# A change to a kernel

A Trainium2 kernel in raw Bass. Each change is traced through the code before it is run; then its result is given, and at the end why.

## The inputs

From the reference program:

~~~python
D_MODEL = 1024
BATCH = 1
SEQ = 256
DEPTH = 4
N_MIXERS = 3
N_A = (DEPTH + 2) // 3
N_B = (DEPTH + 1) // 3
N_C = DEPTH // 3
CONV_WIDTH = 3
RET_HEADS = 4
RET_DK = D_MODEL // RET_HEADS
RET_DV = 2 * RET_DK
RET_VDIM = RET_HEADS * RET_DV
RET_CHUNK = 128
ROPE_BASE = 10000.0
SGU_HALF = 3 * D_MODEL
SGU_GROUPS = 4
SGU_GD = SGU_HALF // SGU_GROUPS
SGU_CHUNK = 128
N_EXPERTS = 16
N_GROUPS = 4
EXPERTS_PER_GROUP = N_EXPERTS // N_GROUPS
TOP_K = 2
D_EXPERT = D_MODEL // 2
PLE_DIM = 256
ALPHA = (2 * DEPTH) ** 0.25
BETA = (8 * DEPTH) ** -0.25
LN_EPS = 1e-5
kernel_name = "hybrid_conv_retention_sgu_moe_deepnorm"
_drawn_inputs = setup_inputs
def setup_inputs(seed: int = 0) -> dict:
    key = jax.random.key(seed)
    ks = jax.random.split(key, 24)
    def nrm(k, shape, scale):
        return jax.random.normal(k, shape, jnp.float32) * scale
    return {
        "x": nrm(ks[0], (BATCH, SEQ, D_MODEL), 1.0),
        "p": nrm(ks[1], (DEPTH, BATCH, SEQ, PLE_DIM), 1.0),
        "a_w_in": nrm(ks[2], (N_A, D_MODEL, 3 * D_MODEL), D_MODEL ** -0.5),
        "a_conv_w": nrm(ks[3], (N_A, CONV_WIDTH, D_MODEL), CONV_WIDTH ** -0.5),
        "a_w_out": nrm(ks[4], (N_A, D_MODEL, D_MODEL), D_MODEL ** -0.5 * BETA),
        "b_w_in": nrm(ks[5], (N_B, D_MODEL, 2 * D_MODEL + 2 * RET_VDIM), D_MODEL ** -0.5),
        "b_w_out": nrm(ks[6], (N_B, RET_VDIM, D_MODEL), RET_VDIM ** -0.5 * BETA),
        "c_w_in": nrm(ks[7], (N_C, D_MODEL, 2 * SGU_HALF), D_MODEL ** -0.5),
        "c_ln_g": 1.0 + nrm(ks[8], (N_C, SGU_HALF), 0.02),
        "c_ln_b": nrm(ks[9], (N_C, SGU_HALF), 0.02),
        "c_w_s": nrm(ks[10], (N_C, SGU_GROUPS, SGU_CHUNK, SGU_CHUNK), 0.5 * SGU_CHUNK ** -0.5),
        "c_b_s": 1.0 + nrm(ks[11], (N_C, SGU_GROUPS, SGU_CHUNK), 0.1),
        "c_w_out": nrm(ks[12], (N_C, SGU_HALF, D_MODEL), SGU_HALF ** -0.5 * BETA),
        "router_w": nrm(ks[13], (D_MODEL, N_EXPERTS), D_MODEL ** -0.5),
        "router_b": nrm(ks[14], (N_EXPERTS,), 0.01),
        "moe_w_gate": nrm(ks[15], (DEPTH, N_EXPERTS, D_MODEL, D_EXPERT), D_MODEL ** -0.5),
        "moe_w_up": nrm(ks[16], (DEPTH, N_EXPERTS, D_MODEL, D_EXPERT), D_MODEL ** -0.5),
        "moe_w_down": nrm(ks[17], (DEPTH, N_EXPERTS, D_EXPERT, D_MODEL), D_EXPERT ** -0.5 * BETA),
        "ln_g": 1.0 + nrm(ks[18], (DEPTH, 2, D_MODEL), 0.02),
        "ln_b": nrm(ks[19], (DEPTH, 2, D_MODEL), 0.02),
        "ple_w_proj": nrm(ks[20], (DEPTH, PLE_DIM, D_MODEL), PLE_DIM ** -0.5),
        "ple_w_gate": nrm(ks[21], (DEPTH, D_MODEL, D_MODEL), D_MODEL ** -0.5),
        "ple_b_gate": nrm(ks[22], (DEPTH, D_MODEL), 0.02),
    }
def setup_inputs(seed=0):
    import zlib
    import numpy as np
    out = dict(_drawn_inputs(seed))
    spreads = {}
    factors = {'c_ln_g': 26.394, 'c_ln_b': 22.346, 'ple_b_gate': 3.499}
    for name, (base, spread) in spreads.items():
        noise = np.random.default_rng([zlib.crc32(name.encode()), seed]).standard_normal(out[name].shape)
        drawn = base * np.exp(spread * noise) if base else spread * noise
        out[name] = __import__('jax').numpy.asarray(drawn.astype(out[name].dtype))
    for name, factor in factors.items():
        out[name] = (out[name] * factor).astype(out[name].dtype)
    return out
~~~

## The kernel

This version passes the check below. Parts that the changes do not touch are left out, as marked.

~~~python
import numpy as np
import concourse.bass as bass
from concourse import mybir
from collections import namedtuple
from contextlib import ExitStack
P = 128
D = 1024
SEQ = 256
T = SEQ // P
DEPTH = 4
KD = D // P
NB = 512
# ... lines 13 to 17 left out
NE, NG = 16, 4
# ... lines 19 to 22 left out
RING = 6
HIGH = 4
SLOT = 4 * NB
HALF = 64
CAP = HALF // T
PAIRS = NE // 2
# ... lines 29 to 43 left out
    for layer, (first, proj, _) in enumerate(slot_starts()):
# ... lines 45 to 52 left out
def dense_before(n, place_of, skipped=()):
    earlier = [m for m in range(n) if place_of[m] == place_of[n] and m not in skipped]
# ... lines 55 to 59 left out
def expert_stream():
    out = []
    for p in range(PAIRS):
        down = [[(p - 1, "down", 2 * c + a) for a in range(2)] for c in range(2)] if p else [[], []]
        gate, up = [[[(p, part, i)] for i in range(4)] for part in ("gate", "up")]
        if p < PAIRS - 1:
            parts = [*gate, *up[:2], down[0], up[2], down[1], up[3]]
        else:
            parts = [*gate, *up[:3], down[0], up[3], down[1]]
        out += sum(parts, [])
    return out + [(PAIRS - 1, "down", i) for i in range(4)]
STREAM = expert_stream()
AT = {job: k for k, job in enumerate(STREAM)}
ROW = {"gate": 0, "up": 4, "down": 8}
# ... lines 74 to 80 stand in the diff
PICK_IN = (3, 8, 4)
MISC_IN = (2, 7, 7)
OVER_IN = (5, 2, 0)
# ... lines 84 to 87 left out
def expert_places():
    starts, out = slot_starts(), []
    for layer in range(DEPTH):
        n = starts[layer][1]
        raw, high = [("raw", i) for i in range(RING)], [("high", i) for i in range(HIGH)]
        tail = [("high", HIGH_OF[n - 3 + i]) for i in range(3)]
        work, xg, y = [("work", i) for i in range(4)], ("xg", 1), ("y", 0)
        free = [("spare", 0), ("spare", 1), ("norm", 0), ("bias", 0)]
        dense = [raw[4], raw[5], high[0]]
        first = [[*free, *work[:3], *dense, xg, work[3], y],
                 [*free, *dense, *work[:2], xg, *work[2:], y],
# ... lines 99 to 111 stand in the diff
            if k >= EXPERT_SLOTS - len(at_end):
                free = [v for v in at_end if last[v] < EXPERT_SLOTS - len(at_end)]
                free = [v for v in free if k - last[v] > 10] or [min(free, key=last.get)]
                at[k] = free[0]
            else:
                at[k] = min(free, key=last.get)
# ... lines 118 to 123 stand in the diff
    inv = (1.0 / (f(10000.0) ** np.linspace(0.0, 1.0, DK // 2, dtype=f))).astype(f)
    ang = pos[:, None] * inv[None, :]
    rot = np.stack([np.cos(ang), np.sin(ang)], 1).astype(f)
    rot = rot.reshape(T, P, 2, DK // 2).transpose(1, 0, 2, 3).copy()
# ... lines 128 to 136 left out
def lay_out(A):
# ... lines 138 to 143 left out
    for layer in range(DEPTH):
# ... lines 145 to 151 left out
        down = A["moe_w_down"][layer].reshape(PAIRS, 2, 2, 2, P, 2, NB).transpose(0, 5, 2, 4, 3, 1, 6)
# ... lines 153 to 162 left out
def build(nc, A, out):
    F = mybir.dt.float32
    FR = mybir.dt.float32r
# ... lines 166 to 171 left out
    with ctx:
        def sb(name, *shape, dt=F):
            return ctx.enter_context(nc.sbuf_tensor(name, [P, *shape], dt))
        def sem(name):
            return ctx.enter_context(nc.semaphore(name))
        WORK = 18432
        RAW, HI = WORK, WORK + RING * SLOT
        EMB = HI + HIGH * SLOT
# ... lines 180 to 186 stand in the diff
            return nc.alloc_sbuf_tensor_at(name, [P, *shape], dt, offset=arena_at + 4 * offset)
        work, work_r = arena("work", 0, WORK), arena("work_r", 0, WORK, dt=FR)
        raw, w_lo = arena("raw", RAW, RING, SLOT), arena("w_lo", RAW, RING, SLOT, dt=FR)
        w_hi = arena("w_hi", HI, HIGH, SLOT, dt=FR)
# ... lines 191 to 197 stand in the diff
        xg = arena("xg", XT, 2, KD, SEQ)
        x_whole = xg[:, 0, :, :]
        emb = arena("emb", EMB, T, D)
        ln_par = arena("ln_par", NORM, 2, D)
        bgate = arena("bgate", BIAS, D)
        ones = sb("ones", P)
        const = sb("const", A["const"].shape[1])
        widths = [P, P, P, CAP, 16, KD * NE, NE, 6 * KD, SGROUPS]
        ends = [sum(widths[:i + 1]) for i in range(len(widths))]
        parts = [const[:, e - w:e] for e, w in zip(ends, widths)]
        ident, before, causal, slot_no, lower, rw, rb, conv_w, sgu_b = parts
# ... lines 209 to 226 left out
        comb = sb("comb", T, NE)
# ... lines 228 to 233 left out
        psum = ctx.enter_context(nc.psum_tensor("psum", [P, 8, NB], F))
        def view(start, size, pattern, of=work, **dims):
            return of[:, start:start + size].rearrange(pattern, **dims)
# ... lines 237 to 256 left out
        Scratch = namedtuple("Scratch", "x_split pick kept norm y hid hT place pw cmp1 cmp2 sums w_over")
        def scratch_of(kind):
            x_at, P0, Y0, M0 = X_IN[kind], PICK_IN[kind] * SLOT, Y_IN[kind] * SLOT, MISC_IN[kind] * SLOT
            return Scratch(
                x_split=[view(SLOT * i, T * D, "p (t n) -> p t n", of=work_r, t=T) for i in x_at],
                pick=view(P0, T * NE * CAP, "p (t n) -> p t n", of=work_r, t=T),
                kept=[view(P0 + T * NE * CAP + SEQ * i, SEQ, "p n -> p n", of=work_r) for i in range(3)],
                norm=view(P0, 2 * D, "p (a n) -> p a n", a=2),
# ... lines 265 to 288 stand in the diff
        xg_over = xg[:, 0, 0:4, :].rearrange("p j (a n) -> p (j a) n", a=2)
        place_over = xT[0][:, 4, :]
        ple = view(0, T * D, "p (t n) -> p t n", t=T)
        sgu_w = emb[:, 0, 0:512].rearrange("p (g s) -> p g s", g=SGROUPS)
        sgu_wT = emb[:, 0, 512:1024].rearrange("p (g s) -> p g s", g=SGROUPS)
        decay = emb[:, 0, :].rearrange("p (h n) -> p h n", h=HEADS)
        p_in = emb[:, 1, 0:T * PLE].rearrange("p (t n) -> p t n", t=T)
        pT = emb[:, 1, 512:1024].rearrange("p (j n) -> p j n", j=2)
# ... lines 297 to 302 left out
        y_hi, y_ready = sem("y_hi"), sem("y_ready")
# ... lines 304 to 322 left out
        xg_in_psum, xg_ready, x_hi_ready, x_lo_ready = (sem("xg_in_psum"), sem("xg_ready"), sem("x_hi_ready"),
                                                        sem("x_lo_ready"))
        pw_ready, cg_ready = sem("pw_ready"), sem("cg_ready")
        place_in_psum, place_ready, put_done = sem("place_in_psum"), sem("place_ready"), sem("put_done")
        sig_ready, silu_ready, h_ready = sem("sig_ready"), sem("silu_ready"), sem("h_ready")
        ht_in_psum, ht_ready = sem("ht_in_psum"), sem("ht_ready")
        ffn_done = sem("ffn_done")
# ... lines 330 to 365 left out
        def expert_arrivals(L, k):
            place = places[L][k]
# ... lines 368 to 397 left out
        def quads(bank, n=4):
            return psum[:, bank, :].rearrange("p (j n) -> p j n", j=n)
        @block.sync
        def _(sp):
            def load(n):
                at, m = RAW_OF[n], dense_before(n, RAW_OF)
                between = [L for L in range(DEPTH) if m is not None and m < starts[L][2] <= n]
                if between:
                    sp.wait_ge(experts_used, last_use(between[-1], ("raw", at)))
                elif m is not None:
                    sp.wait_ge(weights_used, m + 1)
                sp.dma_start(raw[:, at, :], A["slots"][n]).then_inc(slot_full[at], 16)
            def load_x(t):
                sp.dma_start(x[:, t, :], A["x"][0, t * P:(t + 1) * P, :]).then_inc(s_x[t], 16)
            def wait_place(L, k):
                n = starts[L][1]
                kind, i = places[L][k]
                if places[L][k] in places[L][:k]:
                    before_it = max(j for j in range(k) if places[L][j] == places[L][k])
                    sp.wait_ge(experts_used, EXPERT_SLOTS * L + before_it + 1)
                elif kind == "raw":
                    sp.wait_ge(weights_used, max(m for m in range(n + 1) if RAW_OF[m] == i) + 1)
                elif kind == "high":
                    sp.wait_ge(weights_used, max(m for m in range(n) if HIGH_OF[m] == i) + 1)
# ... lines 422 to 428 stand in the diff
                        sp.wait_ge(x_tile_ready, 6 * L - 2)
                elif kind == "x":
                    sp.wait_ge(x_lo_ready, T * (L + 1))
                elif kind == "xg":
                    sp.wait_ge(weights_used, starts[L][0] + MIXER_SLOTS[L % 3][0])
                elif kind == "emb":
                    sp.wait_ge(weights_used, n + 1)
                elif L % 3 == 0 and (kind, i) in (("y", 0), ("work", 3)):
                    sp.wait_ge(gT_ready[L], 2 * T)
                elif L % 3 == 0:
                    if L:
                        sp.wait_ge(x_tile_ready, 6 * L)
                elif L % 3 == 1 and kind == "y":
                    sp.wait_ge(weights_used, starts[L][0] + 28)
                elif L % 3 == 1:
                    sp.wait_ge(*((o_in_psum, 8) if i < 2 else (oT_in_psum, 8)))
                elif kind == "y":
                    sp.wait_ge(mt_in_psum[L], 12)
                elif i < 2:
                    sp.wait_ge(mt_in_psum[L], 4 * (i + 1))
# ... lines 449 to 457 left out
            for L in range(DEPTH):
# ... lines 459 to 465 left out
                for n in range(n_mixer + (2 if L else 0), n_gate):
# ... lines 467 to 470 left out
                    if n == 5:
                        sp.dma_start(const[:, P:], A["const"][:, P:]).then_inc(s_const, 16)
# ... lines 473 to 475 left out
                    load(n)
                sp.wait_ge(flag_ready, L + 1)
                crowded = sp.value_load(flag[0:1, 0:1], min_val=0, max_val=NE)
# ... lines 479 to 484 stand in the diff
                    def load_rest(r, p):
                        wait_over(sp, L, "tensor", "gate", r, p)
                        load_four(p, 1)
                        wait_over(sp, L, "tensor", "up", r, p)
                        load_four(p, 2)
                    load_four(0, 0)
                    for r in range(ROUNDS):
                        with sp.Fori(0, PAIRS - 1) as p:
                            load_rest(r, p)
                            wait_over(sp, L, "tensor", "down", r, p)
                            load_four(p + 1, 0)
                        load_rest(r, PAIRS - 1)
                        if r + 1 < ROUNDS:
                            wait_over(sp, L, "tensor", "down", r, PAIRS - 1)
                            load_four(0, 0)
            for t in range(T):
                for c, ready in enumerate((x_half_ready, x_tile_ready)):
                    cols = slice(c * NB, (c + 1) * NB)
                    sp.wait_ge(ready, 2 * (3 * DEPTH - 1) + t + 1)
                    sp.dma_start(out[0, t * P:(t + 1) * P, cols], x[:, t, cols]).then_inc(s_out, 16)
            sp.wait_ge(s_out, 16 * 2 * T)
        @block.gpsimd
        def _(pool):
# ... lines 508 to 510 left out
            rows = [0]
# ... lines 512 to 549 left out
        def _(pe):
            mm = nc.tensor.matmul
# ... lines 552 to 661 left out
            def gate_slot(L, t, i):
# ... lines 663 to 675 left out
                for j, c in order:
                    bank, start, stop = psum[:, 2 * t + c, :], i + j == 0, i == 3 and j == 1
# ... lines 678 to 836 left out
            def route(L):
# ... lines 838 to 867 left out
                mm(psum[:, 5, 0:T * NE], before[:, :], every, start=True, stop=True).then_inc(rank_in_psum, 1)
                mm(psum[:, 4, 0:T * NE], ones[:, :], every, start=True, stop=True).then_inc(rank_in_psum, 1)
# ... lines 870 to 873 left out
            def columns(e):
                return slice(e * HALF, (e + 1) * HALF)
            def gather(L, Q, i, bank):
                m = scratch[L % 3]
                for j in range(2):
# ... lines 879 to 885 stand in the diff
                for j in range(2):
                    for e in range(2):
                        last = mm(psum[columns(e), bank, :], lhs(j, e), w[:, 2 * j + e, :],
# ... lines 889 to 892 left out
            def put_back(where, what, t, c, start, stop, bank0=0):
                for i in range(2):
                    last = mm(psum[:, bank0 + 2 * t + c, :], where[:, t * P:(t + 1) * P], what[i][:, c * NB:(c + 1) * NB],
                              start=start and i == 0, stop=stop and i == 1)
                return last
            def experts(L):
# ... lines 899 to 908 left out
                def down(p, c, bank):
                    for a in range(2):
                        w = take(p, "down", 2 * c + a)
                        pair_product(bank, lambda j, e: m.hT[:, 2 * a + j, columns(e)], w, a == 0, a == 1
                                     ).then_inc(experts_used, 1)
                def turn(p):
                    pe.wait_ge(h_ready, PAIRS * L + p + 1)
                    turn_hidden(m.hid).then_inc(ht_in_psum, 1)
# ... lines 917 to 926 stand in the diff
                        for part_of_x in m.x_split:
                            mm(psum[:, 2 * t + c, :], ident_r[:, :], part_of_x[:, t, c * NB:(c + 1) * NB],
# ... lines 929 to 935 stand in the diff
                    if p // 2 + 1 < NG:
                        if p:
                            pe.wait_ge(xg_ready, gathered(p - 1, 0))
                        gather(L, p // 2 + 1, p % 2 * 2, 7)
                        pe.wait_ge(place_ready, PAIRS * L + p + 1)
                        gather(L, p // 2 + 1, p % 2 * 2 + 1, 6)
# ... lines 942 to 948 stand in the diff
                for i in range(2):
                    gather(L, 0, i, 5 + i)
                for s in range(4):
                    pe.wait_ge(xg_ready, 16 * L + s + 1)
# ... lines 953 to 963 left out
                for p in range(1, PAIRS):
                    last_pair = p == PAIRS - 1
                    if p % 2 == 0:
                        pe.wait_ge(xg_ready, 16 * L + 4 * (p // 2 + 1))
                    pe.wait_ge(silu_ready, PAIRS * L + p)
# ... lines 969 to 980 stand in the diff
                    wide(p, "up", 5, 0)
                    wide(p, "up", 5, 1)
                    if last_pair:
                        wide(p, "up", 5, 2)
                    if p // 2 + 1 < NG:
                        pe.wait_ge(xg_ready, gathered(p, 1))
                    else:
                        pe.wait_ge(place_ready, PAIRS * L + p + 1)
# ... lines 989 to 999 stand in the diff
                put(PAIRS - 2)
# ... lines 1001 to 1014 stand in the diff
                last.then_inc(ffn_done, 1)
                with pe.If(crowded > 0):
                    o = over[L]
                    with pe.Fori(0, ROUNDS) as r:
                        with pe.Fori(0, PAIRS) as p:
                            pe.wait_ge(o["pick"], 2 * T + (T + 1) * r + (T + 1))
                            wait_over(pe, L, "vector", "weighed", r, p)
                            for q in range(2):
                                for j in range(4):
                                    for t in range(T):
                                        c = (4 * q + j) * P
                                        for a in range(2):
                                            last = mm(rows_of(psum[:, 4 + q, j * P:(j + 1) * P], t), m.x_split[a][:, t, c:c + P],
                                                      m.pick[:, t, bass.ts(p, HALF)], start=a == 0, stop=a == 1)
                                last.then_inc(o["tensor"], 1)
                            wait_over(pe, L, "scalar", "xg1", r, p)
                            for b in range(2):
                                pe.wait_ge(o["full"], 48 * PAIRS * r + 48 * p + 16 * (b + 1))
                                for s in range(4):
                                    last = pair_product(6 + b, lambda j, e: xg_over[:, 2 * s + j, columns(e)],
# ... lines 1035 to 1041 stand in the diff
                            wait_over(pe, L, "scalar", "hT", r, p)
                            pe.wait_ge(o["full"], 48 * PAIRS * r + 48 * p + 48)
                            for c in range(2):
# ... lines 1045 to 1048 left out
                            wait_over(pe, L, "vector", "place", r, p)
# ... lines 1050 to 1078 left out
        def _(act):
            split, stop = [0], [starts[0][2]]
            def copy(dst, src, func=ACT.Copy):
                return nc.scalar.activation(dst, src, func)
            def quad(bank):
                return psum[:, bank, :].rearrange("p (j n) -> p j n", j=4)
            def split_slot(n):
# ... lines 1086 to 1092 left out
                if n < QUICK:
                    for j in range(4):
                        cols = slice(j * NB, (j + 1) * NB)
# ... lines 1096 to 1237 left out
            def split_x(L, t):
                act.wait_ge(weights_used, starts[L][1])
                act.wait_ge(x_tile_ready, 6 * L + t + 1)
                copy(scratch[L % 3].x_split[0][:, t, :], x[:, t, :]).then_inc(x_hi_ready, 1)
            def save_embedding(L, t):
                wait_rows(act, L, t, emb_in_psum, L + 1, starts[L][2])
                for c in range(2):
                    copy(emb[:, t, c * NB:(c + 1) * NB], psum[:, 2 * t + c, :]).then_inc(emb_ready, 1)
# ... lines 1246 to 1249 left out
            def experts(L):
                n_gate = starts[L][2]
                m = scratch[L % 3]
                def save_gather(Q, i, bank):
                    act.wait_ge(xg_in_psum, 16 * L + 4 * Q + i + 1)
                    copy(xg[:, Q % 2, 2 * i:2 * i + 2, :], quads(bank, 2)).then_inc(xg_ready, 1)
                def save_hT(p):
                    act.wait_ge(ht_in_psum, PAIRS * L + p + 1)
# ... lines 1258 to 1264 stand in the diff
                    act.wait_ge(experts_used, expert_done(L, p, "gate", 3))
                    copy(m.hid, psum[:, 4, :], ACT.Sigmoid).then_inc(sig_ready, 1)
                for p in range(PAIRS - 1):
# ... lines 1268 to 1273 left out
                    if p == 1:
                        act.wait_ge(experts_used, EXPERT_SLOTS * L + LAST_K + 1)
                        for t in range(T):
# ... lines 1277 to 1291 stand in the diff
                    o = over[L]
                    for r in range(ROUNDS):
                        i = PAIRS * r
                        with act.Fori(0, PAIRS) as p:
                            for q in range(2):
                                wait_over(act, L, "tensor", f"xg{q}", r, p)
                                copy(xg_over[:, 4 * q:4 * q + 4, :], quad(4 + q)).then_inc(o["scalar"], 1)
                            wait_over(act, L, "tensor", "gate", r, p)
                            copy(m.hid, psum[:, 6, :], ACT.Sigmoid).then_inc(o["scalar"], 1)
                            wait_over(act, L, "tensor", "turn", r, p)
                            copy(m.hT[:, :, :], quad(4)).then_inc(o["scalar"], 1)
                            wait_over(act, L, "tensor", "down", r, p)
                            for c in range(2):
                                copy(y_over[0][:, c * NB:(c + 1) * NB], psum[:, 6 + c, :]).then_inc(o["scalar"], 1)
            save_tile(0, 0)
            for L in range(DEPTH):
# ... lines 1308 to 1323 left out
                for t in range(T):
# ... lines 1325 to 1329 left out
                    for c in range(2):
                        cols = slice(c * NB, (c + 1) * NB)
# ... lines 1332 to 1334 left out
        def _(dve):
# ... lines 1336 to 1339 left out
            def link(ins, beside=None):
                step(ins)
                done = steps[0]
                if beside is not None:
                    beside()
                dve.wait_ge(dve_step, done)
            tt, ts, stt = nc.vector.tensor_tensor, nc.vector.tensor_scalar, nc.vector.scalar_tensor_tensor
            split, stop = [0], [starts[0][2]]
            def rest(lo, whole, hi):
                return tt(lo, whole, hi.bitcast(F), ALU.subtract)
# ... lines 1350 to 1356 left out
            def split_slot(n):
                if n < QUICK:
                    for j in range(4):
                        cols = slice(j * NB, (j + 1) * NB)
# ... lines 1361 to 1408 left out
            def layer_norm(t, k, banks_read=None):
# ... lines 1410 to 1416 left out
                def subtract_mean(i):
                    cols = slice(i * NB, (i + 1) * NB)
# ... lines 1419 to 1422 left out
                for c, ready in enumerate((x_half_ready, x_tile_ready)):
                    cols = slice(c * NB, (c + 1) * NB)
# ... lines 1425 to 1480 left out
            def retention_mixer(L):
# ... lines 1482 to 1505 left out
                def normalize(first):
# ... lines 1507 to 1512 left out
                    rows = moments([nstat[:, k, :] for k in jobs])
# ... lines 1514 to 1524 left out
                for h in range(HEADS):
                    dve.wait_ge(score_in_psum, h + 1)
                    bank = psum[:, 4 + h, :]
# ... lines 1528 to 1607 left out
            def route(L):
                TG = T * NG
                cmp1, cmp2, sums = scratch[L % 3][-4:-1]
                low = lower.rearrange("p (i j) -> p i j", i=4)
# ... lines 1612 to 1657 left out
                link(nc.vector.tensor_reduce(bigmax[:, :], big[:, :], X, ALU.max))
                nc.vector.tensor_copy(flag[:, :], bigmax[:, :]).then_inc(flag_ready, 1)
                link(nc.vector.reciprocal(den[:, :], den[:, :]))
                link(stt(comb[:, :, :], cw[:, :, :], 1 / ALPHA, den[:, :].unsqueeze(2).broadcast_to([P, T, NE]),
                         ALU.mult, ALU.mult))
                split_behind(starts[L][1] - 1)
            def choose(L, t, part):
                n = part.stop - part.start
# ... lines 1666 to 1707 stand in the diff
                    save_place(p)
                    weigh_pair(p + 1)
# ... lines 1710 to 1725 stand in the diff
                crowded = dve.value_load(flag[0:1, 0:1], min_val=0, max_val=NE)
                with dve.If(crowded > 0):
                    o = over[L]
                    dve.wait_ge(ffn_done, T * (L + 1))
                    rows = [(x[:, t, c * NB:(c + 1) * NB], psum[:, 2 * t + c, :]) for t in range(T) for c in range(2)]
                    for of_x, bank in rows:
                        nc.vector.tensor_copy(of_x, bank).then_inc(o["pick"], 1)
                    dve.wait_ge(o["pick"], 2 * T)
                    for r in range(ROUNDS):
# ... lines 1735 to 1737 left out
                        ts(key[:, :, :], key[:, :, :], float(-CAP), None, ALU.add).then_inc(o["pick"], 1)
                        dve.wait_ge(o["pick"], 2 * T + (T + 1) * r + 1)
                        for t in range(T):
# ... lines 1741 to 1747 stand in the diff
                            nc.vector.tensor_reduce(cg[:, PAIRS:PAIRS + 1], psum[:, 5, 0:SEQ], X, ALU.add
                                                    ).then_inc(o["vector"], 1)
                            ts(place_over, psum[:, 5, 0:SEQ], 0.0, None, ALU.is_gt).then_inc(o["vector"], 1)
                            wait_over(dve, L, "vector", "cg", r, p)
                            wait_over(dve, L, "tensor", "up", r, p)
                            stt(m.hid, psum[:, 7, :], cg[:, PAIRS:PAIRS + 1], m.hid, ALU.mult, ALU.mult
                                ).then_inc(o["vector"], 1)
                            for c in range(2):
                                cols = slice(c * NB, (c + 1) * NB)
                                wait_over(dve, L, "scalar", f"y{c}", r, p)
                                rest(y_over[1][:, cols], psum[:, 6 + c, :], y_over[0][:, cols]).then_inc(o["vector"], 1)
# ... lines 1759 to 1765 left out
                    for of_x, bank in rows:
                        nc.vector.tensor_copy(bank, of_x).then_inc(o["pick"], 1)
                    nc.vector.bn_stats(stats[:, 0, 0, :], x[:, 0, 0:NB]).then_inc(o["vector"], 1)
# ... lines 1769 to 1771 left out
            for L in range(DEPTH):
# ... lines 1773 to 1802 left out
                for t in range(T):
# ... lines 1804 to 1806 left out
                    for c in range(2):
                        cols = slice(c * NB, (c + 1) * NB)
# ... lines 1809 to 1815 left out
                    for c, ready in enumerate((x_half_ready, x_tile_ready)):
                        cols = slice(c * NB, (c + 1) * NB)
# ... lines 1818 to 1836 left out
~~~

## The check

Each version is built for the chip and then run in the instruction-level simulator with its race detector on. The run must end, and the outputs must be finite and agree with the reference within bounds. A version can fail by a data race, a semaphore race, a deadlock, NaN or inf, wrong values, a read of memory that it has not written, or a refusal by the build. The simulator fills memory that was never written with NaN and refuses most reads of bytes that still belong to an earlier tile.

## Change 1, to the kernel above

~~~diff
--- before.py
+++ after.py
@@ -74,7 +74,7 @@
 EARLY_K, LATE_K, LAST_K = 3, 9, 10
 WHOLE = 2
 QUICK = 4
-LATER = range(3, 7)
+MERGED = 6
 SLOTS_IN = ((6, 7, 8, 4), (2, 3, 4, 5), (0, 1, 3, 6))
 Y_IN = (5, 6, 2)
 X_IN = ((0, 1), (0, 1), (5, 8))
@@ -99,13 +99,13 @@
                  [*free, *dense, work[0], xg, *work[1:], y]][layer % 3]
         order = [*first, raw[3], tail[0], raw[0], tail[1], raw[1], tail[2], raw[2], ("x", 0), ("emb", 0)]
         n_first = len(order)
-        once = {xg: EARLY_K, y: LATE_K, ("emb", 0): LAST_K}
+        once = {("spare", 0): 0, xg: EARLY_K, y: LATE_K, ("emb", 0): LAST_K}
         turns = iter([k for k in range(n_first) if k not in once.values()])
         loads = [once[place] if place in once else next(turns) for place in order]
         at = dict(zip(loads, order))
         ring = [place for place in order if place not in once]
         last = {at[k]: k for k in loads if at[k] in ring}
-        given_up = {high[i + 1]: AT[p, "down", 1] for i, p in enumerate(LATER[:3])}
+        given_up = {high[1]: AT[4, "down", 1]}
         at_end = [*raw, high[0], *work, ("x", 0)]
         for k in range(n_first, EXPERT_SLOTS):
             free = [v for v in ring if k < given_up.get(v, EXPERT_SLOTS)]
@@ -118,6 +118,13 @@
             last[at[k]] = k
         out.append(([at[i] for i in range(EXPERT_SLOTS)], loads + list(range(n_first, EXPERT_SLOTS))))
     return out
+def output_parts(p):
+    everything = slice(0, P)
+    if p >= MERGED:
+        return [(everything, 0)]
+    if p % 2 == 0:
+        return [(everything, t) for t in range(T)]
+    return [(slice(CAP * q, CAP * (q + 1)), (q + 1) % 2) for q in range(4)]
 def shape_constants():
     f = np.float32
     pos = np.arange(SEQ, dtype=f)
@@ -180,7 +187,8 @@
         XT = EMB + T * D
         NORM = XT + 2 * KD * SEQ
         BIAS = NORM + 2 * D
-        ARENA = BIAS + SLOT
+        SPARE = BIAS + SLOT
+        ARENA = SPARE + 2 * SLOT
         sb("arena", ARENA)
         arena_at = nc.sbuf_base - 4 * ARENA
         def arena(name, offset, *shape, dt=F):
@@ -191,7 +199,8 @@
         expert_at = {"work": arena("expert_work", 0, 9, SLOT), "raw": raw, "high": arena("expert_high", HI, HIGH, SLOT),
                      "emb": arena("expert_emb", EMB, 1, SLOT), "norm": arena("expert_norm", NORM, 1, SLOT), "bias": arena("expert_bias", BIAS, 1, SLOT),
                      "xg": arena("expert_xg", XT, 2, SLOT),
-                     "spare": sb("expert_spare", 2, SLOT)}
+                     "spare": arena("expert_spare", SPARE, 2, SLOT)}
+        spare_r = arena("spare_r", SPARE, SLOT, dt=FR)
         x = sb("x", T, D)
         expert_at["x"] = x[:, :, :].rearrange("p t n -> p (t n)").unsqueeze(1)
         xT = [arena("xT_hi", XT, KD, SEQ, dt=FR), arena("xT_lo", XT + KD * SEQ, KD, SEQ, dt=FR)]
@@ -265,24 +274,29 @@
                 y=[view(Y0 + D * i, D, "p n -> p n", of=work_r) for i in range(2)],
                 hid=view(M0, FE, "p n -> p n"),
                 hT=view(M0 + 512, FE, "p (j n) -> p j n", j=4),
-                place=[view(M0 + a, SEQ, "p n -> p n", of=work_r) for a in (1024, 1536)],
-                pw=view(M0 + 1280, SEQ, "p (t n) -> p t n", t=T),
+                place=view(M0 + 1024, SEQ, "p n -> p n", of=work_r),
+                pw=view(M0 + 1280, 2 * SEQ, "p (b t n) -> p b t n", b=2, t=T),
                 cmp1=view(M0 + 1792, T * NG * 32, "p (r i j) -> p r i j", i=4, j=8),
                 cmp2=view(M0 + 1536, T * 32, "p (r i j) -> p r i j", i=4, j=8),
                 sums=view(M0 + 1664, T * NG * 6, "p (r i) -> p r i", i=6),
                 w_over=expert_at["work"][:, OVER_IN[kind]:OVER_IN[kind] + 4, :])
         scratch = [scratch_of(kind) for kind in range(3)]
-        def outputs(L, p):
-            if p not in LATER:
+        def outputs(L, p, t):
+            if p == MERGED:
+                home = xT[0][:, :, :].rearrange("p j n -> p (j n)")
+            elif p > MERGED or t == 0:
                 return scratch[L % 3].y
-            if p == LATER[-1]:
-                home = xT[0][:, :, :].rearrange("p j n -> p (j n)")
             else:
-                home = w_hi[:, 1 + LATER.index(p), :]
+                home = spare_r[:, :] if p < 4 else w_hi[:, 1, :]
             return [home[:, D * i:D * (i + 1)] for i in range(2)]
         def place_of(L, p):
             m = scratch[L % 3]
-            return m.kept[p - LATER[0]] if p in LATER[:3] else m.place[p % 2]
+            return m.place if p < 2 or p == PAIRS - 1 else m.kept[p // 2 - 1]
+        def high_parts(L, p, c, i):
+            before = [len(output_parts(q)) for q in range(PAIRS)]
+            return 2 * (L * sum(before) + sum(before[:p])) + c * before[p] + i + 1
+        def quad_rows(v, t):
+            return bass.AP(v.tensor, v.offset + CAP * t, [list(v.ap[0]), [P + CAP * (1 - 2 * t), 2], [HALF, 2], [1, CAP]])
         def rows_of(v, t, experts=2):
             return v.rearrange("p (e h s) -> p h e s", e=experts, h=T)[:, t]
         y_over = [xT[1][:, 4 * i:4 * i + 4, :].rearrange("p j n -> p (j n)") for i in range(2)]
@@ -422,7 +436,9 @@
                 elif kind == "bias":
                     sp.wait_ge(x_tile_ready, 6 * L)
                 elif kind == "spare":
-                    if L:
+                    if L and i == 0:
+                        sp.wait_ge(ffn_done, T * L)
+                    elif L:
                         sp.wait_ge(experts_used, last_use(L - 1, ("spare", i)))
                 elif kind == "norm":
                     if L:
@@ -479,6 +495,7 @@
                 with sp.If(crowded > 0):
                     o = over[L]
                     sp.wait_ge(experts_used, EXPERT_SLOTS * (L + 1))
+                    sp.wait_ge(ffn_done, T * (L + 1))
                     def load_four(p, b):
                         sp.dma_start(scratch[L % 3].w_over, A["experts"][L, p, 4 * b:4 * b + 4].rearrange("s q n -> q s n")
                                      ).then_inc(o["full"], 16)
@@ -879,7 +896,7 @@
                     chunk = slice((2 * i + j) * P, (2 * i + j + 1) * P)
                     for t in range(T):
                         for a in range(2):
-                            last = mm(rows_of(psum[:, bank, j * SEQ:(j + 1) * SEQ], t, 4), m.x_split[a][:, t, chunk],
+                            last = mm(quad_rows(psum[:, bank, j * SEQ:(j + 1) * SEQ], t), m.x_split[a][:, t, chunk],
                                       m.pick[:, t, Q * P:(Q + 1) * P], start=a == 0, stop=a == 1)
                 last.then_inc(xg_in_psum, 1)
             def pair_product(bank, lhs, w, start, stop):
@@ -917,10 +934,10 @@
                 def put(p):
                     pe.wait_ge(place_ready, PAIRS * L + p + 1)
                     pe.wait_ge(y_ready, 2 * (PAIRS * L + p + 1))
-                    for t in range(1 if p in LATER else T):
+                    for t in range(T if p == 1 else 1):
                         for c in range(2):
-                            last = put_back(place_of(L, p), outputs(L, p), t, c, p == 0, False)
-                    if p not in LATER:
+                            last = put_back(place_of(L, p), outputs(L, p, t), t, c, p == 1, False)
+                    if p == 1:
                         last.then_inc(put_done, 1)
                 def add_x(t):
                     for c in range(2):
@@ -929,7 +946,7 @@
                                start=False, stop=False)
                 def put_later(p):
                     for c in range(2):
-                        put_back(place_of(L, p), outputs(L, p), 1, c, False, False)
+                        put_back(place_of(L, p), outputs(L, p, 1), 1, c, False, False)
                 def gathered(p, half):
                     return 16 * L + 4 * (p // 2 + 1) + p % 2 * 2 + half + 1
                 def more(p):
@@ -942,7 +959,7 @@
                 def turn_pick(p):
                     pe.wait_ge(pw_ready, PAIRS * L + p + 1)
                     for t in range(T):
-                        last = nc.tensor.transpose(psum[:, 6, t * P:(t + 1) * P], m.pw[:, t, :], ident[:, :])
+                        last = nc.tensor.transpose(psum[:, 6, t * P:(t + 1) * P], m.pw[:, p % 2, t, :], ident[:, :])
                     last.then_inc(place_in_psum, 1)
                 pe.wait_ge(pick_ready, 2 * T * L + T)
                 pe.wait_ge(x_lo_ready, T * (L + 1))
@@ -969,12 +986,14 @@
                     for s in range(4):
                         wide(p, "gate", 4, s)
                     turn(p - 1)
-                    if p == 2:
+                    if p == 3:
                         pe.wait_ge(emb_ready, 4 * (L + 1))
-                    if p > 1:
+                    if p == 1:
+                        pe.wait_ge(xg_ready, gathered(0, 1))
+                    elif p % 2:
                         put(p - 2)
                     else:
-                        pe.wait_ge(xg_ready, gathered(0, 1))
+                        pe.wait_ge(y_ready, 2 * (PAIRS * L + p - 1))
                     turn_pick(p)
                     more(p)
                     pe.wait_ge(ht_ready, PAIRS * L + p)
@@ -989,11 +1008,9 @@
                     down(p - 1, 0, 6)
                     if not last_pair:
                         wide(p, "up", 5, 2)
-                        pe.wait_ge(y_ready, 2 * (PAIRS * L + p) - 1)
-                        down(p - 1, 1, 6)
+                        down(p - 1, 1, 7)
                     wide(p, "up", 5, 3)
-                pe.wait_ge(y_ready, 2 * (PAIRS * (L + 1) - 1) - 1)
-                down(PAIRS - 2, 1, 6)
+                down(PAIRS - 2, 1, 7)
                 turn(PAIRS - 1)
                 pe.wait_ge(ident_ready, 1)
                 add_x(0)
@@ -1001,14 +1018,15 @@
                 pe.wait_ge(ht_ready, PAIRS * (L + 1))
                 down(PAIRS - 1, 0, 4)
                 pe.wait_ge(place_ready, PAIRS * (L + 1))
-                down(PAIRS - 1, 1, 7)
+                pe.wait_ge(y_ready, 2 * (PAIRS * (L + 1) - 1) - 1)
+                down(PAIRS - 1, 1, 6)
                 pe.wait_ge(y_ready, 2 * PAIRS * (L + 1) - 1)
                 put_back(place_of(L, PAIRS - 1), m.y, 0, 0, False, True).then_inc(put_half, 1)
-                put_later(LATER[1])
+                put_later(3)
                 pe.wait_ge(y_ready, 2 * PAIRS * (L + 1))
                 put_back(place_of(L, PAIRS - 1), m.y, 0, 1, False, True).then_inc(ffn_done, 1)
                 add_x(1)
-                for p in (LATER[0], *LATER[2:]):
+                for p in (5, MERGED):
                     put_later(p)
                 for c in range(2):
                     last = put_back(place_of(L, PAIRS - 1), m.y, 1, c, False, True)
@@ -1035,7 +1053,7 @@
                                                         quarters_of(m.w_over[:, s, :]), s == 0, s == 3)
                                 last.then_inc(o["tensor"], 1)
                             for t in range(T):
-                                last = nc.tensor.transpose(psum[:, 5, t * P:(t + 1) * P], m.pw[:, t, :], ident[:, :])
+                                last = nc.tensor.transpose(psum[:, 5, t * P:(t + 1) * P], m.pw[:, 0, t, :], ident[:, :])
                             last.then_inc(o["tensor"], 1)
                             wait_over(pe, L, "vector", "h", r, p)
                             transpose4(4, [m.hid[:, k * P:(k + 1) * P] for k in range(4)]).then_inc(o["tensor"], 1)
@@ -1258,7 +1276,8 @@
                     copy(m.hT[:, :, :], quad(5)).then_inc(ht_ready, 1)
                 def save_y(p, c, bank):
                     act.wait_ge(experts_used, expert_done(L, p, "down", 2 * c + 1))
-                    copy(outputs(L, p)[0][:, c * NB:(c + 1) * NB], psum[:, bank, :]).then_inc(y_hi, 1)
+                    for rows, t in output_parts(p):
+                        copy(outputs(L, p, t)[0][rows, c * NB:(c + 1) * NB], psum[rows, bank, :]).then_inc(y_hi, 1)
                 for i in range(4):
                     save_gather(0, i, (5, 6, 7, 5)[i])
                 def sigmoid(p):
@@ -1277,15 +1296,15 @@
                             save_embedding(L, t)
                     if p:
                         save_y(p - 1, 0, 6)
-                        save_y(p - 1, 1, 6)
+                        save_y(p - 1, 1, 7)
                 save_hT(PAIRS - 2)
                 sigmoid(PAIRS - 1)
                 save_y(PAIRS - 2, 0, 6)
-                save_y(PAIRS - 2, 1, 6)
+                save_y(PAIRS - 2, 1, 7)
                 save_hT(PAIRS - 1)
                 stop[0] = starts[L + 1][2] if L + 1 < DEPTH else n_gate + 4
                 save_y(PAIRS - 1, 0, 4)
-                save_y(PAIRS - 1, 1, 7)
+                save_y(PAIRS - 1, 1, 6)
                 act.wait_ge(flag_ready, L + 1)
                 crowded = act.value_load(flag[0:1, 0:1], min_val=0, max_val=NE)
                 with act.If(crowded > 0):
@@ -1666,42 +1685,48 @@
                 return tt(scratch[L % 3].pick[:, t, part.start * CAP:part.stop * CAP].rearrange("p (e s) -> p e s", e=n),
                           slot_no.unsqueeze(1).broadcast_to([P, n, CAP]),
                           key[:, t, part].unsqueeze(2).broadcast_to([P, n, CAP]), ALU.is_equal)
-            def weigh(pw, of_pair, weight):
+            def weigh(pw, first, of_pair, weight):
                 for t in range(T):
-                    last = tt(rows_of(pw[:, t, :], t), of_pair[:, t].bitcast(F).rearrange("p (e s) -> p e s", e=2),
+                    last = tt(rows_of(pw[:, first, t, :], t ^ first), of_pair[:, t].bitcast(F).rearrange("p (e s) -> p e s", e=2),
                               weight[:, t].unsqueeze(2).broadcast_to([P, 2, CAP]), ALU.mult)
                 return last
             def experts(L):
                 n_gate = starts[L][2]
                 m = scratch[L % 3]
                 def save_y(p, c, bank):
-                    dve.wait_ge(y_hi, 2 * (PAIRS * L + p) + c + 1)
                     cols = slice(c * NB, (c + 1) * NB)
-                    high, low = outputs(L, p)
-                    rest(low[:, cols], psum[:, bank, :], high[:, cols]).then_inc(y_ready, 1)
+                    parts = output_parts(p)
+                    for i, (rows, t) in enumerate(parts):
+                        dve.wait_ge(y_hi, high_parts(L, p, c, i if p % 2 else len(parts) - 1))
+                        high, low = outputs(L, p, t)
+                        last = rest(low[rows, cols], psum[rows, bank, :], high[rows, cols])
+                    last.then_inc(y_ready, 1)
                 def weigh_pair(p):
                     if p:
                         dve.wait_ge(place_in_psum, PAIRS * L + p)
                     else:
                         dve.wait_ge(pick_ready, 2 * T * (L + 1))
-                    weigh(m.pw, m.pick[:, :, p * HALF:(p + 1) * HALF], comb[:, :, 2 * p:2 * p + 2]).then_inc(pw_ready, 1)
+                    weigh(m.pw, p % 2, m.pick[:, :, p * HALF:(p + 1) * HALF], comb[:, :, 2 * p:2 * p + 2]).then_inc(pw_ready, 1)
                 def silu(p):
                     dve.wait_ge(sig_ready, PAIRS * L + p + 1)
                     tt(m.hid, m.hid, psum[:, 4, :], ALU.mult).then_inc(silu_ready, 1)
                 def save_place(p):
                     dve.wait_ge(place_in_psum, PAIRS * L + p + 1)
                     nc.vector.tensor_reduce(cg[:, p:p + 1], psum[:, 6, 0:SEQ], X, ALU.add).then_inc(cg_ready, 1)
-                    if p == 2:
-                        dve.wait_ge(put_done, 3 * L + 1)
-                    elif p > 5:
-                        dve.wait_ge(put_done, 3 * (L + 1))
-                    ts(place_of(L, p), psum[:, 6, 0:SEQ], 0.0, None, ALU.is_gt).then_inc(place_ready, 1)
+                    spot = place_of(L, p)
+                    if p == PAIRS - 1:
+                        dve.wait_ge(put_done, L + 1)
+                    if p < MERGED and p % 2:
+                        dve.wait_ge(place_ready, PAIRS * L + p)
+                        stt(spot, psum[:, 6, 0:SEQ], 0.0, spot.bitcast(F), ALU.is_gt, ALU.add).then_inc(place_ready, 1)
+                    else:
+                        ts(spot, psum[:, 6, 0:SEQ], 0.0, None, ALU.is_gt).then_inc(place_ready, 1)
                 def hidden(p):
                     dve.wait_ge(silu_ready, PAIRS * L + p + 1)
                     dve.wait_ge(cg_ready, PAIRS * L + p + 1)
                     dve.wait_ge(experts_used, expert_done(L, p, "up", 3))
                     stt(m.hid, psum[:, 5, :], cg[:, p:p + 1], m.hid, ALU.mult, ALU.mult).then_inc(h_ready, 1)
-                link(nc.vector.memset(m.pw[:, :, :], 0.0))
+                link(nc.vector.memset(m.pw[:, :, :, :], 0.0))
                 weigh_pair(0)
                 silu(0)
                 for p in range(PAIRS - 1):
@@ -1710,16 +1735,16 @@
                     if p:
                         silu(p)
                         save_y(p - 1, 0, 6)
-                        save_y(p - 1, 1, 6)
+                        save_y(p - 1, 1, 7)
                     hidden(p)
                 save_place(PAIRS - 1)
                 silu(PAIRS - 1)
                 save_y(PAIRS - 2, 0, 6)
                 hidden(PAIRS - 1)
-                save_y(PAIRS - 2, 1, 6)
+                save_y(PAIRS - 2, 1, 7)
                 stop[0] = starts[L + 1][2] if L + 1 < DEPTH else n_gate + 4
                 save_y(PAIRS - 1, 0, 4)
-                save_y(PAIRS - 1, 1, 7)
+                save_y(PAIRS - 1, 1, 6)
                 dve.wait_ge(put_half, L + 1)
                 row_stats(0, 0)
                 dve.wait_ge(flag_ready, L + 1)
@@ -1741,7 +1766,7 @@
                             choose(L, t, slice(0, NE)).then_inc(o["pick"], 1)
                         dve.wait_ge(o["pick"], 2 * T + (T + 1) * (r + 1))
                         with dve.Fori(0, PAIRS) as p:
-                            weigh(m.pw, m.pick[:, :, bass.ts(p, HALF)], comb[:, :, bass.ts(p, 2)]).then_inc(o["vector"], 1)
+                            weigh(m.pw, 0, m.pick[:, :, bass.ts(p, HALF)], comb[:, :, bass.ts(p, 2)]).then_inc(o["vector"], 1)
                             wait_over(dve, L, "scalar", "sigmoid", r, p)
                             tt(m.hid, m.hid, psum[:, 6, :], ALU.mult).then_inc(o["vector"], 1)
                             wait_over(dve, L, "tensor", "place", r, p)
~~~

### Trace

1. The hunks in order.
- Constants: `LATER` goes, `MERGED = 6` comes.
- `expert_places`: spare 0 is used once, at load 0; only `high[1]` is given up, at `AT[4,"down",1]`.
- `output_parts(p)` is new: one part for p≥6, two for even p, four row bands for odd p.
- The arena grows by the two spare slots and `spare_r` aliases slot 0.
- Scratch: one `place`, `pw` with two buffers. `outputs`, `place_of`, `high_parts` and `quad_rows` are new or rewritten.
- SP: `spare` 0 waits on `ffn_done`; the crowded branch also waits on it.
- PE: gather output pattern, `put`, `turn_pick`, the y waits, and the second down half to bank 7 (bank 6 for the last pair).
- ACT and DVE: `save_y` by parts, `weigh` with `first`, `save_place` accumulating, `put_done` counted once a layer.

2. Does the merged layout give the right sum? A pair's slot row is 64e+32h+s. For even pairs `weigh` writes h=t (`t ^ first`, first=0); for odd pairs h=1-t. So for token tile t the even pair's place is nonzero only in rows h=t and the odd pair's only in rows h=1-t. Adding them gives 0 or 1. The y home for tile t must hold even rows where h=t and odd rows where h=1-t. Even p copies all rows to both homes. Odd p then writes band q (h=q%2) to home `(q + 1) % 2` = 1-h. Bands 0 and 2 go to t=1, bands 1 and 3 to t=0. The sum is right.

3. Does the gather agree? `quad_rows` starts at 32t, with pair step 128+32(1-2t), expert step 64 and 32 slots. For t=0 the starts are 0, 64, 160, 224; for t=1 they are 32, 96, 128, 192. Odd pairs are swapped, as in step 2. The count is 2·2·32=128, equal to the moving width `Q * P:(Q + 1) * P`. The partition dim is copied from `v.ap[0]`, and all later steps stay inside 256 columns of one bank. Each `start` group ends (a=1) before the next opens, so clearing the bank's bits harms no open group. The overflow path keeps `rows_of(..., t)` and calls `weigh(m.pw, 0, ...)`, which match each other.

4. Which pairs are put, and from where? Odd p runs `put(p - 2)`: p=3 puts 1, p=5 puts 3, p=7 puts 5; then `put(PAIRS - 2)` is 6 and the tail puts 7. Tile 0 gets 1, 3, 5, 6, 7. Tile 1 gets 1 (T=2 there), then later 3, 5, 6, 7. Each merged pair is included once. `start` is p==1, in banks 0–3, after `emb_ready` at p==3 immediately before that put. Complete.

5. Are the y homes overwritten too soon? `m.y` and `spare_r` hold pairs 0/1. Pair 2 is written in iteration 3 after `experts_used` of its down products, which PE issues after `put(1)`; matmuls complete in program order by the Trainium skill's TensorE page. Pair 4 goes to `m.y` and `w_hi[1]` in iteration 5 after `put(3)` tile 0. `spare_r` stays untouched until `put_later(3)`. Pair 6 goes to `xT[0]`, which is xg half 0; Q=3 uses half 1 and Q=2 ended with pair 5. Pair 7 takes `m.y` after `put(5)` in iteration 7. All hold.

6. Can an odd write overtake DVE's reading of the even high part? For pair 1, PE in iteration 2 runs `pe.wait_ge(y_ready, 2 * (PAIRS * L + p - 1))` = 2(8L+1), so both halves of pair 0 are finished before PE issues down(1). ACT waits on that down product. Pair 3 is covered by 2(8L+3) in iteration 4, pair 5 likewise in 6. The same chain orders DVE's own low writes, and ACT's rewrite of the high part.

7. Semaphore numbers. Parts per pair are 2,4,2,4,2,4,1,1, sum 20, so `y_hi` rises 40 a layer. For L=0, p=1, c=1, i=0, `high_parts` gives 2·2+4+0+1=9: pair 0 made 4, c=0 made 4, and the next is 9. For p=7, c=1: 2·19+1+0+1=40. For even p the wait is for the last part, so ACT has left the bank when DVE reads. `y_ready` still rises once per (p,c), on the last of in-order DVE instructions.

8. PSUM: for odd p, can ACT read band i+1 while DVE reads band i of one bank? Yes, they overlap, but the bands are 32 aligned partitions, and the Trainium skill's PSUM page says different quadrants of one bank run clean. Starts 0, 32, 64, 96 match between PSUM and SBUF operands, and `rest` has only one SBUF input. Not a collision.

9. Bank 7. In iteration p the gather writes bank 7; before down(p-1,1,7) PE waits `gathered(p, 1)`, which covers ACT's copy of both gathers. For p≥6 no gather follows the one in iteration 5, already waited for. The next use is the gather or down of p+1, after a y wait for 2(8L+p), which includes pair p-1's second half. For pair 6, `put(5)` has waited 2(8L+6) before down(6,1,7). Bank 6 for down(7,1) waits 2·(8(L+1)-1)-1, pair 6's first half. `turn_pick` on bank 6 follows the y wait as well. No early write found.

10. Could those waits cycle? `turn(p-1)` already needs `h_ready` of p-1, issued by DVE after save_y(p-2, 1). The even-p wait is thus already met when reached. At the tail, DVE runs `hidden(7)` before save_y(6,1); PE issues down(6,1,7) without a wait and then `turn(7)`. No cycle.

11. `place` and `pw`. `save_place` for odd p waits `place_ready` 8L+p, exactly the even pair's increment, before reading `spot`. `kept[0..2]` serve 2/3, 4/5, 6; `place` serves 0/1 and 7, where 7 waits `put_done` L+1 after `put(1)` read both tiles. `pw` spans M0+1280 to 1792, covering `cmp2` and `sums`; `route` closes with a `link` on comb before the memset, which is itself linked. Weighing p+1 waits for `place_in_psum` of p, while that buffer's last reader was p-1. The untouched half of each buffer stays zero since `first` is fixed per buffer. The `stt` operands are one PSUM and one SBUF, legal.

12. Homes lent by weights. Spare 0 has only k=0, consumed long before save_y(0). The next layer's load waits `ffn_done` 2L; PE reads `spare_r` before the first of those increments. That wait asks only for the previous layer's end, as do the bias loads' `x_tile_ready` waits. `high[1]` takes no load from `AT[4,"down",1]` on, and save_y(4,0) waits for that very job. In the crowded branch `w_over` overlaps `m.y` in kinds 0 and 2, and SP now waits `ffn_done`. The spare bytes only move into the arena, so space is unchanged. The guard for the next splits into `w_hi` is left out; `w_hi[1]` is read in the same tail as before.

13. No fault was found. The riskiest new access is the odd pair's partial overwrite of homes that still hold the even pair, closed by the even-p `y_ready` wait; next is the quadrant overlap of ACT and DVE in one bank. The remaining doubt is in unseen SP and split guards. The forecast is a pass.

Verdict before the run: it passes the check (chance of passing: 80 in 100).

### Result

The version passed the check. It also gave the right result on a Trainium2 chip.

## Why change 1 passed

A near version failed with a data race:

~~~text
PsumBankConflict: PSUM bank conflict (core 0): DVE READ(psum) and the earlier Activation READ(psum) both use PSUM bank 6, partitions 0-31, and nothing orders them: the earlier instruction is Activation instruction #87 and engine DVE is only synchronized with Activation instructions through #86.
Prior Instruction I-9632 : ACT Activation out=[dt.float32r@spare_r_61_set:[[2048, 128], [1, 512]]] in=[dt.float32@psum_set+3072:[[4096, 128], [1, 512]], 0, 1, 0] func=ActivationFunctionType.Copy  update:S[y_hi]++1
[cut]
~~~

From that version to this one:

~~~diff
--- before.py
+++ after.py
@@ -496,4 +496,5 @@
                     o = over[L]
                     sp.wait_ge(experts_used, EXPERT_SLOTS * (L + 1))
+                    sp.wait_ge(ffn_done, T * (L + 1))
                     def load_four(p, b):
                         sp.dma_start(scratch[L % 3].w_over, A["experts"][L, p, 4 * b:4 * b + 4].rearrange("s q n -> q s n")
@@ -1695,6 +1696,7 @@
                 def save_y(p, c, bank):
                     cols = slice(c * NB, (c + 1) * NB)
-                    for i, (rows, t) in enumerate(output_parts(p)):
-                        dve.wait_ge(y_hi, high_parts(L, p, c, i))
+                    parts = output_parts(p)
+                    for i, (rows, t) in enumerate(parts):
+                        dve.wait_ge(y_hi, high_parts(L, p, c, i if p % 2 else len(parts) - 1))
                         high, low = outputs(L, p, t)
                         last = rest(low[rows, cols], psum[rows, bank, :], high[rows, cols])
~~~

The easiest place to break was DVE's `save_y`. An even pair below `MERGED` now makes ACT copy the whole bank twice, once per token tile, each copy adding one to `y_hi`. DVE then reads that same bank in `rest(low[rows, cols], psum[rows, bank, :], high[rows, cols])`. Waiting only for the first copy would let DVE read while ACT's second copy still reads the bank.

The line that prevents it is `dve.wait_ge(y_hi, high_parts(L, p, c, i if p % 2 else len(parts) - 1))`: for even p, both parts wait for the last copy. For odd p the wait stays at part i, because the four parts are separate 32-row bands, and the PSUM page says different quadrants of one bank run clean.

The near version waited `high_parts(L, p, c, i)`. Its message names DVE READ against Activation READ on bank 6, partitions 0-31. The earlier instruction, Activation #87, writes `spare_r`, the t=1 home of an even pair, with a 128-row copy, and DVE is synchronized only through #86: one copy short. The deciding rule, two engines on one bank and quadrant must be ordered, reads included, comes from the message and the PSUM page alike. The `ffn_done` line also differs; that message does not test it.

The trace in hindsight. Step 7 decided it: "for even p the wait is for the last part, so ACT has left the bank when DVE reads"; step 8 closed the odd case by quadrants. Recounted, 9 for pair 1 and 40 for pair 7 are right.

Step 4 holds: for tile 1, pairs 3, 5 and 6 come from `put_later`, and 7 comes from the closing `put_back(place_of(L, PAIRS - 1), m.y, 1, c, False, True)`. The set of pairs is complete.

The pass settles, for the checker, the bank 6 and 7 handovers and the part counts. Step 13 ranked the partial overwrite first and the bank overlap second; the near run failed on an overlap of ACT and DVE in one bank, but in an even pair's whole-bank copies, which share quadrants, not in the odd pair's bands. Step 12 leaves the `w_hi` split guards to left-out lines.

To carry over. When one PSUM copy is split into several that each increment a semaphore, check that another engine reading that bank waits for the last copy touching the same quadrant, even when both only read.
